# A change to a kernel

A Trainium2 kernel in raw Bass. Each change is traced through the code before it is run; then its result is given, and at the end why.

## The inputs

From the reference program:

~~~python
D_MODEL = 1024
BATCH = 1
SEQ = 1024
DEPTH = 1
DEC_BATCH = 8
DEC_SEQ = 8
PAST_LEN = 4096
PAGE_SIZE = 128
BRANCH_WIDTH = 512
N_BRANCH = 3
A_HEADS = 8
A_NOPE = 64
A_ROPE = 32
A_QK = A_NOPE + A_ROPE
A_VDIM = BRANCH_WIDTH // A_HEADS
KV_LORA = 256
Q_LORA = 384
ROPE_BASE = 10000.0
Q_BLOCK = 128
B_HEADS = 8
B_EXPAND = 128
B_VDIM = BRANCH_WIDTH // B_HEADS
B_FDIM = B_HEADS * B_EXPAND
HGRN_CHUNK = 32
N_MEM = 256
C_HEADS = 4
C_HDIM = BRANCH_WIDTH // C_HEADS
EPS = 1e-6
SPLITS = (Q_LORA, KV_LORA, A_ROPE, BRANCH_WIDTH, B_FDIM, B_FDIM, BRANCH_WIDTH, BRANCH_WIDTH,
          BRANCH_WIDTH, BRANCH_WIDTH, N_BRANCH * D_MODEL)
D_IN = sum(SPLITS)
kernel_name = "hybrid_mla_hgrn2_memxattn_gated_step"
_drawn_inputs = setup_inputs
def setup_inputs(seed: int = 0) -> dict:
    key = jax.random.key(seed)
    ks = jax.random.split(key, 24)
    f32 = jnp.float32
    n_pages = PAST_LEN // PAGE_SIZE
    n_used = DEC_BATCH * n_pages
    n_phys = n_used + n_used // 4
    def nrm(k, shape, sc):
        return jax.random.normal(k, shape, f32) * sc
    def gain(k, shape):
        return 1.0 + 0.1 * jax.random.normal(k, shape, f32)
    page_table = jax.random.permutation(ks[5], n_phys)[:n_used].reshape(DEC_BATCH, n_pages).astype(jnp.int32)
    return {
        "x_prompt": nrm(ks[0], (BATCH, SEQ, D_MODEL), 1.0),
        "x_sample": nrm(ks[1], (DEC_BATCH, DEC_SEQ, D_MODEL), 1.0),
        "mem_prompt": nrm(ks[2], (BATCH, N_MEM, D_MODEL), 1.0),
        "cache_kv_latent": nrm(ks[3], (DEPTH, n_phys, PAGE_SIZE, KV_LORA), 1.0),
        "cache_k_rope": nrm(ks[4], (DEPTH, n_phys, PAGE_SIZE, A_ROPE), 1.0),
        "page_table": page_table,
        "state_hgrn": nrm(ks[6], (DEPTH, DEC_BATCH, B_HEADS, B_EXPAND, B_VDIM), 0.5),
        "cache_mem_k": nrm(ks[7], (DEPTH, DEC_BATCH, N_MEM, C_HEADS, C_HDIM), 1.0),
        "cache_mem_v": nrm(ks[8], (DEPTH, DEC_BATCH, N_MEM, C_HEADS, C_HDIM), 1.0),
        "g_norm": gain(ks[9], (DEPTH, D_MODEL)),
        "w_in": nrm(ks[10], (DEPTH, D_MODEL, D_IN), D_MODEL ** -0.5),
        "g_q_lora": gain(ks[11], (DEPTH, Q_LORA)),
        "w_uq": nrm(ks[12], (DEPTH, Q_LORA, A_HEADS, A_QK), Q_LORA ** -0.5),
        "g_kv_lora": gain(ks[13], (DEPTH, KV_LORA)),
        "w_uk": nrm(ks[14], (DEPTH, KV_LORA, A_HEADS, A_NOPE), KV_LORA ** -0.5),
        "w_uv": nrm(ks[15], (DEPTH, KV_LORA, A_HEADS, A_VDIM), KV_LORA ** -0.5),
        "lb_logits": nrm(ks[16], (DEPTH + 1, B_FDIM), 1.0),
        "g_hgrn_out": gain(ks[17], (DEPTH, B_VDIM)),
        "g_mem_norm": gain(ks[18], (DEPTH, D_MODEL)),
        "w_mem_kv": nrm(ks[19], (DEPTH, D_MODEL, 2 * BRANCH_WIDTH), D_MODEL ** -0.5),
        "w_branch": nrm(ks[20], (DEPTH, N_BRANCH, BRANCH_WIDTH, D_MODEL), BRANCH_WIDTH ** -0.5),
        "w_out": nrm(ks[21], (DEPTH, D_MODEL, D_MODEL), D_MODEL ** -0.5),
        "g_final": gain(ks[22], (D_MODEL,)),
    }
def setup_inputs(seed=0):
    import zlib
    import numpy as np
    out = dict(_drawn_inputs(seed))
    spreads = {}
    factors = {'cache_kv_latent': 6.839,
     'cache_k_rope': 8.0,
     'g_q_lora': 8.0,
     'cache_mem_k': 5.263,
     'cache_mem_v': 4.138}
    for name, (base, spread) in spreads.items():
        noise = np.random.default_rng([zlib.crc32(name.encode()), seed]).standard_normal(out[name].shape)
        drawn = base * np.exp(spread * noise) if base else spread * noise
        out[name] = __import__('jax').numpy.asarray(drawn.astype(out[name].dtype))
    for name, factor in factors.items():
        out[name] = (out[name] * factor).astype(out[name].dtype)
    return out
~~~

## The kernel

This version passes the check below. Parts that the changes do not touch are left out, as marked.

~~~python
from contextlib import ExitStack
import concourse.bass as bass
from concourse import mybir
F32 = mybir.dt.float32
F32R = mybir.dt.float32r
I32 = mybir.dt.int32
BF16 = mybir.dt.bfloat16
ALU = mybir.AluOpType
ACT = mybir.ActivationFunctionType
AX = mybir.AxisListType
D = 1024
DC = D // 128
TP = 1024
NB, NS = 8, 8
TN = NB * NS
T = TP + TN
TILES = TP // 128
# ... lines 18 to 22 left out
HB, VB = 8, 64
# ... lines 24 to 28 left out
C_F, C_QB, C_I, C_ZB, C_QC, C_ZC, C_G = 1184, 2208, 3232, 3744, 4256, 4768, 5280
# ... lines 30 to 34 left out
    def __init__(self, eng, sem, base=0):
        self.eng, self.sem, self.base, self.n = eng, sem, base, 0
# ... lines 37 to 40 left out
def build(nc, x_prompt, x_sample, mem_prompt, lat_pool, rope_pool, page_table, state_in, mem_k, mem_v,
# ... lines 42 to 45 left out
    with ctx:
        WORDS = 53200
        with nc.sbuf_tensor("sb", [128, WORDS], F32) as sb:
# ... lines 49 to 58 left out
        def sem(name):
            sems.append(nc.alloc_semaphore(name))
            return sems[-1]
# ... lines 62 to 85 left out
        gate = keep.take(3 * 4, T)
# ... lines 87 to 140 left out
        tiles += [(x_sample.rearrange("b t d -> (b t) d"), TN, hT, TP, gn)]
# ... lines 142 to 288 left out
        def masked(high, x):
            return nc.vector.tensor_scalar(high.bitcast(I32), x.bitcast(I32), -4096, None, ALU.bitwise_and)
        def flat(w):
            return w.rearrange("p c e -> p (c e)")
# ... lines 293 to 303 left out
        s_z = [sem(f"gate_slab_loaded{i}") for i in range(3)]
# ... lines 305 to 314 left out
        with nc.Block() as block:
            @block.sync
            def _(sp):
                def first_gate(n):
                    sp.dma_start(gateRaw, w_cols[:, :, C_ZA + 128 * n:C_ZA + 128 * n + 128]).then_inc(s_z[n], 16)
# ... lines 320 to 342 left out
            def _(act):
# ... lines 344 to 347 left out
                def high_part(c):
                    act.wait_ge(s_hl, c + 1)
                    n = T if c < DC else DC * 128
                    nc.scalar.copy(highStageR[c % 2][:, 0:n], highStage[c % 2][:, 0:n]).then_inc(s_hh, 1)
# ... lines 352 to 355 left out
                for n, (dst, _, _) in enumerate(chunk_dst):
# ... lines 357 to 361 left out
                    for x, src in zip(token_pieces(dst), spans(4 * (n % 2), rows, r0)):
                        ins = nc.scalar.copy(x, src)
# ... lines 364 to 369 left out
                def memory(n):
                    act.wait_ge(s_mkv, n + 1)
                    nc.scalar.copy((mkNat if n < 2 else mvNat)[:, n % 2, :], bank(3 + 4 * (n % 2))).then_inc(s_mkv_ev, 1)
# ... lines 373 to 377 left out
                for i in range(1, TILES, 2):
                    act.wait_ge(s_nt, i + 1)
                    nc.scalar.copy(natural[i], bank(4 + i % 4, n=KVL + ROPE)).then_inc(s_nt_ev[1], 1)
            @block.vector
            def _(dve):
                chain = Chain(dve, s_v2)
                for c in range(DC):
                    if c >= 2:
                        dve.wait_ge(s_hd[c % 2], 32 * (c // 2))
                    masked(highStage[c % 2], hT[:, c, :]).then_inc(s_hm, 1)
                    dve.wait_ge(s_hm, c + 1)
                    nc.vector.tensor_tensor(lowStageR[c % 2], hT[:, c, :], highStage[c % 2], ALU.subtract).then_inc(s_hl, 1)
                for n in range(2):
                    dve.wait_ge(s_hd[n], 32 * DC // 2)
                    dve.wait_ge(s_z[n], 16)
                    high, low = highStage[n][:, 0:DC * 128], lowStageR[n][:, 0:DC * 128]
                    masked(high, flat(gateRaw)).then_inc(s_hm, 1)
                    dve.wait_ge(s_hm, DC + n + 1)
                    nc.vector.tensor_tensor(low, flat(gateRaw), high, ALU.subtract).then_inc(s_hl, 1)
# ... lines 397 to 416 left out
                chain.link(nc.vector.tensor_copy(ckvNewT, ckvT[:, :, TP:T]))
                nc.vector.tensor_copy(kpeNewT[0:32, :], kT[64:96, TP:T]).then_inc(s_kpe, 1)
# ... lines 419 to 484 left out
        oT = work.take(4, TP)
# ... lines 486 to 499 left out
        kT3 = [kT] + [work.take(TP) for _ in range(3)]
# ... lines 501 to 557 left out
        ITEMS4 = 16
        work = Arena(after_mem, after_attn_in)
        hHigh_at = work.at
        hLowR = [rounded(f"h_low{c}", c * T, 1, T)[:, 0, :] for c in range(DC)]
        hHighR = [rounded(f"h_high{c}", hHigh_at + c * T, 1, T)[:, 0, :] for c in range(DC)]
        high4_at = [after_prob, after_prob + DC * 128, after_oNat + DC * 128]
        low4_at = [after_hm - 2 * DC * 128, after_hm - DC * 128, after_oNat]
        zLow = [Arena(at, WORDS).take(DC, 128) for at in low4_at]
        zLowR = [rounded(f"gate_weights_low{i}", at, DC, 128) for i, at in enumerate(low4_at)]
        zHigh = [Arena(at, WORDS).take(DC, 128) for at in high4_at]
        zHighR = [rounded(f"gate_weights_high{i}", at, DC, 128) for i, at in enumerate(high4_at)]
        second_high_at = gate_at + 4 * T
        secondHighR = rounded("second_gate_weights_high", second_high_at, DC, 128)
        qc_at = WORDS - HC * T
        qcT = Arena(qc_at, WORDS).take(HC, T)
# ... lines 573 to 579 stand in the diff
        s_ze = sem("gate_evacuated")
        LAST_PAIR = STEPS3 * (PAIRS3 - 1)
        with nc.Block() as block:
            @block.sync
            def _(sp):
                for i in range(TILES + 1):
                    rows = 128 if i < TILES else TN
                    sp.wait_ge(s_nt_ev[i % 2], i // 2 + 1)
                    if i < TILES:
                        lat, pe_ = lat_p[0, 0, 128 * i:128 * i + 128, :], rope_p[0, 0, 128 * i:128 * i + 128, :]
                    else:
                        lat, pe_ = (a[0].rearrange("b t c -> (b t) c") for a in (lat_s, rope_s))
                    sp.dma_start(lat, natural[i][0:rows, 0:KVL]).then_inc(s_st, 16)
                    sp.dma_start(pe_, natural[i][0:rows, KVL:KVL + ROPE]).then_inc(s_st, 16)
                for c in range(DC):
                    sp.dma_start(hLowR[c].bitcast(F32), lD[:, c, :]).then_inc(s_hr, 16)
                for n in range(2):
                    sp.dma_start(flat(zLowR[n]).bitcast(F32), zD[1][:, n, :]).then_inc(s_hr, 16)
# ... lines 598 to 605 left out
                for n in range(2):
                    sp.dma_start(flat((zHighR[0], secondHighR)[n]).bitcast(F32), zD[0][:, n, :]).then_inc(s_hr, 16)
# ... lines 608 to 617 left out
            def _(act):
                def unit(m, v):
# ... lines 620 to 626 left out
                    elif u == U_QL:
                        act.wait_ge(s_u, UNITS * n + u + 1)
                        nc.scalar.copy(qLat[:, :, :, n, :],
                                       bank(b, n=128).rearrange("p (c b t) -> p c b t", c=2, b=NB)).then_inc(s_ua, 1)
                def low(g):
                    k = min(tile_of(g) + 1, 4) * 128
                    act.wait_ge(s_pt, g + 1)
                    nc.scalar.copy(probT[g % 4][:, 0:k], bank(4, n=k)).then_inc(s_pa, 1)
# ... lines 635 to 638 left out
                for j in range(TILES):
                    act.wait_ge(s_v, j + 1)
                    nc.scalar.copy(vAll[:, j, :], bank(V_BANK[j % 4])).then_inc(s_v_ev, 1)
# ... lines 642 to 661 left out
            def _(dve):
# ... lines 663 to 684 left out
                def rope_keep(n):
                    dve.wait_ge(s_qrot, n + 1)
                    src = qT3[n % 4][64:96, TP:T].rearrange("p (b t) -> p b t", b=NB)
# ... lines 688 to 700 left out
                def out(i):
                    m, j = i // TILES, TILES - 1 - i % TILES
                    dve.wait_ge(s_o, i + 1)
                    nc.vector.tensor_copy(oT[:, m, 128 * j:128 * j + 128], bank(6 + i % 2, n=128)).then_inc(s_oe, 1)
                dve.wait_ge(s_rot, 64)
                nc.vector.tensor_scalar(sinT[96:112, :], sinT[96:112, :], -1.0, None, ALU.mult).then_inc(s_sg3, 1)
                for copy3 in kT3[1:]:
                    nc.vector.tensor_copy(copy3[64:96, 0:TP], kT[64:96, 0:TP]).then_inc(s_kr3, 1)
# ... lines 709 to 744 left out
            def _(pe):
                def unit(m, v):
# ... lines 747 to 769 left out
                    else:
                        wait_unit_out(pe, n, U_WT)
                        wait_unit_out(pe, n, U_Q[-1])
                        for c in range(2):
                            mm = nc.tensor.matmul(bank(b, at=TN * c, n=TN), wkT_h[0:NOPE, c, :],
                                                  qT3[n % 4][0:NOPE, TP:T], start=True, stop=True,
                                                  skip_group_check=True)
                    mm.then_inc(s_u, 1)
                def scores(g):
# ... lines 779 to 787 left out
                    slot = 2 * (g % 2)
                    for b in range(2):
# ... lines 790 to 793 left out
                        mm = nc.tensor.matmul(bank(slot + b, n=cols), q[0:QK, 128 * j:128 * j + 128],
                                              k[0:QK, 512 * b:512 * b + cols], start=True, stop=diag >= 512)
                        if diag < 512:
                            mm = nc.tensor.matmul(bank(slot + b, at=diag, n=128), identB, causalB,
# ... lines 798 to 863 left out
        out4 = [gate[:, n, :] for n in range(8)] + [qcT[:, h, :] for h in range(HC)] + [gate[:, n, :] for n in range(8, 12)]
        def gate_weights(eng, n):
            c0 = first4[n // 4] + 128 * (n % 4)
            eng.dma_start(zLow[n % 3], w_cols[:, :, c0:c0 + 128]).then_inc(s_z[n % 3], 16)
        with nc.Block() as block:
            @block.sync
            def _(sp):
                for n in range(2, ITEMS4):
                    if n >= 3:
                        sp.wait_ge(s_zc, n - 2)
                    gate_weights(sp, n)
                sp.wait_ge(s_hf, 1)
                for b in range(R4):
# ... lines 877 to 906 stand in the diff
                    act.wait_ge(s_zc, n + 1)
                    for x, src in zip(token_pieces(out4[n]), spans(4 * (n % 2))):
                        if 8 <= n < 12:
                            ins = nc.scalar.activation(x, src, ACT.Copy, scale=SCALE_C)
                        else:
                            ins = nc.scalar.activation(x, src, ACT.Silu)
                    ins.then_inc(s_ze, 1)
            @block.tensor
# ... lines 915 to 922 stand in the diff
                        w_high, w_low = secondHighR if n == 1 else zHighR[n % 3], zLowR[n % 3]
                        for part, (w, x) in enumerate(((w_high, high), (w_high, low), (w_low, high))):
                            for s, (t0, tn) in enumerate(TOKEN_SPANS):
                                mm = nc.tensor.matmul(bank(4 * (n % 2) + s, n=tn), w[:, c, :], x[:, t0:t0 + tn],
                                                      start=c == 0 and part == 0, stop=c == DC - 1 and part == 2)
                        if n == ITEMS4 - 1 and c == KEYS_OVER - 1:
                            mm.then_inc(s_hf, 1)
                    mm.then_inc(s_zc, 1)
        work = Arena(base, WORDS)
        LSLOTS = 6
        HS = HA * NS
        G = 8
        PAIRS = NB // 2
# ... lines 936 to 982 left out
        def gather(pool, j):
            p, g, slot = j // G, j % G, j % LSLOTS
            for a in range(2):
                rows = rows_of_page[:, G * (2 * p + a) + g:G * (2 * p + a) + g + 1]
                pool.indirect_dma_start(out=lat[slot][:, a, :], out_offset=None, in_=lat_rows,
                                        in_offset=bass.IndirectOffsetOnAxis(ap=rows, axis=0)).then_inc(s_kv[slot], 16)
                pool.indirect_dma_start(out=rop[slot][:, a, :], out_offset=None, in_=rope_rows,
                                        in_offset=bass.IndirectOffsetOnAxis(ap=rows, axis=0)).then_inc(s_kv[slot], 16)
        work = Arena(after_attn_in, qc_at)
        pc = work.take(3, M)
        pcT = work.take(2, 2, TP)
# ... lines 994 to 1029 left out
        def at_step(q, place):
            return {"maximum": 12, "exponentials": 13, "turn": 14, "turned": 15, "attend": 16, "normalise": 18,
                    "output": 19, "gate": 20}[place] + 12 * q
# ... lines 1033 to 1036 left out
        with nc.Block() as block:
# ... lines 1038 to 1051 left out
            def _(act):
                def turned(n):
# ... lines 1054 to 1057 left out
                    nc.scalar.copy(pcT[:, h % 2, :, 128 * j:128 * j + 128],
                                   bank(4, n=256).rearrange("p (c q) -> p c q", c=2)).then_inc(s_cte, 1)
                def keys(u):
# ... lines 1061 to 1064 left out
                    nc.scalar.copy(dst, bank(5)).then_inc(s_kte, 1)
# ... lines 1066 to 1093 left out
            def _(dve):
# ... lines 1095 to 1101 left out
                def gated(h):
                    dve.wait_ge(s_co, h + 1)
                    g = gate[:, 8 + h, 0:TP]
                    nc.vector.tensor_tensor(g, ps[:, 0:TP], g, ALU.mult).then_inc(s_cg, 1)
                def new_tokens(n, q):
# ... lines 1107 to 1122 left out
                    elif n == at_step(q, "gate"):
                        dve.wait_ge(s_nf, q + 1)
                        for h in range(HC):
                            g = gate[:, 8 + h, TP + 32 * q:TP + 32 * q + 32].rearrange("p (r t) -> p r t", r=R4)
                            o = bank(7 - q).rearrange("p (h r g t) -> p h r g t", h=HC, r=R4, g=HC)[:, h, :, h, :]
                            nc.vector.tensor_tensor(g, o, g, ALU.mult)
                for n in range(NQ):
# ... lines 1130 to 1133 left out
                    if n == 0:
                        dve.wait_ge(s_qx0, 1)
                        for hx in range(HC):
                            nc.vector.tensor_copy(qx[:, hx, :, NS * hx:NS * hx + NS],
                                                  qcT[:, hx, TP:T].rearrange("p (b t) -> p b t", b=NB)).then_inc(s_qx, 1)
# ... lines 1139 to 1273 left out
        with nc.Block() as block:
            @block.sync
            def _(sp):
# ... lines 1277 to 1282 left out
                sp.dma_start(spill[:, 4:8, :], gate[:, 8:12, :]).then_inc(s_spill, 16)
                sp.dma_start(spill[:, 0:4, 0:TP], gate[:, 0:4, 0:TP]).then_inc(s_spill, 16)
# ... lines 1285 to 1289 left out
                sp.dma_start(spill[:, 0:4, TP:T], aNew).then_inc(s_spill, 16)
# ... lines 1291 to 1306 left out
            def _(act):
                for k in range(STEPS + 1):
                    if k - 1 in FIRST_SPLITS:
                        i = FIRST_SPLITS.index(k - 1)
                        act.wait_ge(s_il0, i + 1)
                        nc.scalar.copy(vHighR[i], vHigh[i]).then_inc(s_ih0, 1)
# ... lines 1313 to 1326 left out
                    if k + 1 < STEPS and not is_new(k + 1):
                        j = group_of(k + 1)
                        for c in range(2):
                            act.wait_ge(s_t, 5 * j + c + 1)
                            nc.scalar.copy(latT[:, 0, c, :], bank(c)).then_inc(s_la, 1)
                        act.wait_ge(s_t, 5 * j + 5)
                        nc.scalar.copy(ropT.rearrange("p a t -> p (a t)"), bank(0, n=256)).then_inc(s_la, 1)
            @block.vector
            def _(dve):
# ... lines 1336 to 1385 left out
                nc.vector.tensor_copy(aNew, gate[:, 0:4, TP:T]).then_inc(s_an, 1)
                for k in range(STEPS + 2):
                    if k in FIRST_SPLITS:
# ... lines 1389 to 1391 left out
                        masked(vHigh[i], v).then_inc(s_im0, 1)
                        dve.wait_ge(s_im0, i + 1)
                        nc.vector.tensor_tensor(vLowR[i], v, vHigh[i], ALU.subtract).then_inc(s_il0, 1)
# ... lines 1395 to 1422 left out
            def _(pe):
                def turn(k):
                    j = group_of(k)
                    slot = j % LSLOTS
                    pe.wait_ge(s_kv[slot], 64 * (j // LSLOTS) + 64)
                    for a in range(2):
                        for c in range(2):
                            for i in range(4):
                                mm = nc.tensor.transpose(bank(2 * a + c, at=128 * i, n=128),
                                                         lat[slot][:, a, KVL * i + 128 * c:KVL * i + 128 * c + 128], ident)
                            mm.then_inc(s_t, 1)
                    pe.wait_ge(s_la, 3 * j + 1)
                    for a in range(2):
                        mm = nc.tensor.transpose(bank(0, at=128 * a, n=128), rop[slot][:, a, :], ident)
# ... lines 1437 to 1476 left out
                def attend(k):
# ... lines 1478 to 1485 left out
                    else:
                        slot = group_of(k) % LSLOTS
                        for i in range(4):
                            for a in range(2):
                                mm = nc.tensor.matmul(bank(7, HS, n=KVL, r0=HS * a), pt[:, i, HS * a:HS * a + HS],
                                                      lat[slot][:, a, KVL * i:KVL * i + KVL], start=i == 0, stop=i == 3,
# ... lines 1492 to 1553 left out
        vN = nc.dram_tensor("values", [TP, BW], F32, kind="Internal").ap()
# ... lines 1555 to 1568 left out
        with nc.Block() as block:
            @block.sync
            def _(sp):
# ... lines 1572 to 1580 left out
                for a, c0 in enumerate((C_F, C_QB)):
                    sp.dma_start(wfq[:, a], w_cols[:, :, c0:c0 + 128]).then_inc(s_wfq[a], 16)
# ... lines 1583 to 1587 left out
            def _(act):
                for i in (2, 3):
                    act.wait_ge(s_il, i - 1)
                    nc.scalar.copy(vHighR[i], vHigh[i]).then_inc(s_ih, 1)
                act.wait_ge(s_lm, 2)
                nc.scalar.activation(lt[:, 1:3, :], lt[:, 1:3, :], ACT.Exp).then_inc(s_le, 1)
                for a in range(2):
                    act.wait_ge(s_qlw, a + 1)
                    nc.scalar.copy(flat(wfqHighR[a]), flat(wfqHigh[:, a])).then_inc(s_qh, 1)
                for i in range(TILES + 1):
                    rows = 128 if i < TILES else TN
                    act.wait_ge(s_vp, i + 1)
                    nc.scalar.copy(vB[0:rows, i, :], bank(i % 8, rows)).then_inc(s_ve, 1)
            @block.vector
            def _(dve):
                chain = Chain(dve, s_v7)
                for i in (2, 3):
                    masked(vHigh[i], vslab[:, 2 * i:2 * i + 2, :]).then_inc(s_im, 1)
                    dve.wait_ge(s_im, i - 1)
                    nc.vector.tensor_tensor(vLowR[i], vslab[:, 2 * i:2 * i + 2, :], vHigh[i], ALU.subtract).then_inc(s_il, 1)
# ... lines 1608 to 1618 left out
                for a in range(2):
                    nc.vector.tensor_tensor(lt[:, 1 + a, :], lg[:, a, :], lt[:, 0, :], ALU.subtract).then_inc(s_lm, 1)
# ... lines 1621 to 1626 left out
                chain.link(nc.vector.tensor_tensor(lbv, lt[:, 4, :], lt[:, 1, :], ALU.subtract))
                nc.vector.tensor_scalar(lbc, lbv, -1.0, 1.0, ALU.mult, ALU.add).then_inc(s_v7, 1)
                for a in range(2):
                    dve.wait_ge(s_wfq[a], 16)
                    masked(flat(wfqHigh[:, a]), flat(wfq[:, a])).then_inc(s_qm, 1)
                    dve.wait_ge(s_qm, a + 1)
                    nc.vector.tensor_tensor(flat(wfqLowR[a]), flat(wfq[:, a]), flat(wfqHigh[:, a]), ALU.subtract)\
# ... lines 1634 to 1659 left out
        prod = [None] + [work.take((T if lv <= 3 else TP) >> lv) for lv in range(1, 8)]
# ... lines 1661 to 1671 left out
        ORDER = (1, 0, 2)
# ... lines 1673 to 1724 left out
        def tokens_of(lv):
            return T if lv <= 3 else TP
# ... lines 1727 to 1730 left out
        with nc.Block() as block:
            @block.sync
            def _(sp):
                def load_next(n, a):
                    if n < HB:
                        c0 = (C_F, C_QB)[a] + 128 * n
                    else:
                        c0 = C_G + D * ORDER[2 * (n - HB) + a]
                    sp.wait_ge(s_g, 2 * n - 1 + a)
                    sp.dma_start(wfq[:, a], w_cols[:, :, c0:c0 + 128]).then_inc(s_wfq[a], 16)
# ... lines 1741 to 1782 left out
            def _(act):
                def weights(n, a):
                    act.wait_ge(s_qlw, 2 * n + a + 1)
                    nc.scalar.copy(flat(wfqHighR[a]), flat(wfqHigh[:, a])).then_inc(s_qh, 1)
# ... lines 1787 to 1790 left out
                def gather_left(h, lv):
                    m = 1 << (lv - 1)
                    act.wait_ge(s_uk, 7 * h + lv - 1)
                    nc.scalar.copy(kL.rearrange("p (b r) -> p b r", r=m), pairs(kB[h % 2], m, TP)[:, :, 0, :]).then_inc(s_kl, 1)
                def keep_output(h):
# ... lines 1796 to 1799 left out
                    dst = oR[64 * hh:64 * hh + 64, 0:TP].rearrange("p (j a t) -> p a j t", a=2, t=128)
                    for a in range(2):
                        nc.scalar.copy(dst[:, a], bank(7, 64, r0=64 * a).rearrange("p (j t) -> p j t", t=128))\
                            .then_inc(s_oe8, 1)
                    nc.scalar.copy(oR[64 * hh:64 * hh + 64, TP:T], bank(6, 64, n=TN)).then_inc(s_oe8, 1)
# ... lines 1805 to 1812 left out
                for n in range(HB + 1):
# ... lines 1814 to 1823 left out
                    if runs:
                        weights(n, 1)
# ... lines 1826 to 1834 left out
                    if runs:
# ... lines 1836 to 1840 left out
                        for b in range(NB):
                            ins = nc.scalar.activation(sDec[:, b, :], s0[:, b, :], ACT.Copy,
                                                       scale=prod[3][:, (TP >> 3) + b:(TP >> 3) + b + 1])
# ... lines 1844 to 1846 left out
                        nc.scalar.copy(attC[:, 6].rearrange("p j t -> p (j t)"), bank(level_bank(7), n=256)).then_inc(s_c7, 1)
                        act.wait_ge(s_kn, n)
                        nc.scalar.copy(kN.rearrange("p j k -> p (j k)"), ps[:, 3 * 512:5 * 512]).then_inc(s_kne, 1)
                        nc.scalar.copy(kNs[0:TN, :], bank(5, TN, n=128)).then_inc(s_kne, 1)
                    weights(n + 1, 0)
# ... lines 1852 to 1856 left out
                for i in range(2):
                    act.wait_ge(s_fl, i + 1)
                    nc.scalar.copy(flat(firstHighR[i]), flat(firstHigh[:, i])).then_inc(s_fh, 1)
# ... lines 1860 to 1864 left out
            def _(dve):
# ... lines 1866 to 1876 left out
                def normalise(p):
                    dve.wait_ge(s_sp8, p + 1)
                    nc.vector.tensor_tensor(oR[:, 0:TP], oR[:, 0:TP], ps[:, 3 * 512:5 * 512], ALU.mult).then_inc(s_on8, 1)
                    nc.vector.tensor_tensor(oR[:, TP:T], oR[:, TP:T], bank(5, at=384, n=TN), ALU.mult).then_inc(s_on8, 1)
                def gated(p):
                    dve.wait_ge(s_on8, 2 * p + 2)
                    g = gate[:, 4 + p, :]
                    nc.vector.scalar_tensor_tensor(g, oR, gho, g, ALU.mult, ALU.mult).then_inc(s_og8, 1)
                def weights(n, a):
                    dve.wait_ge(s_wfq[a], 16 * n + 16)
                    masked(flat(wfqHigh[:, a]), flat(wfq[:, a])).then_inc(s_qm, 1)
                    dve.wait_ge(s_qm, 2 * n + a + 1)
                    nc.vector.tensor_tensor(flat(wfqLowR[a]), flat(wfq[:, a]), flat(wfqHigh[:, a]), ALU.subtract)\
                        .then_inc(s_qlw, 1)
                def first_weights():
                    dve.wait_ge(s_fw, 32)
                    dve.wait_ge(s_av, HB - 1)
                    for i in range(2):
                        masked(flat(firstHigh[:, i]), flat(firstLow[:, i])).then_inc(s_fm, 1)
                        dve.wait_ge(s_fm, i + 1)
                        nc.vector.tensor_tensor(flat(firstLowR[i]), flat(firstLow[:, i]), flat(firstHigh[:, i]), ALU.subtract)\
# ... lines 1898 to 1947 left out
                weights(1, 0)
                for n in range(1, HB + 1):
                    h, p = n - 1, norm_pair(n)
                    for lv in range(8):
# ... lines 1952 to 1960 left out
                        if lv == 1:
                            weights(n, 1)
# ... lines 1963 to 1966 left out
                        if lv == 6:
                            weights(n + 1, 0)
# ... lines 1969 to 1988 left out
            def _(pe):
# ... lines 1990 to 2004 left out
                def level(h, lv):
                    n = h + 1
                    q, k = qB[h % 2], kB[h % 2]
                    if lv == 0:
# ... lines 2009 to 2014 left out
                        nc.tensor.matmul(bank(5, TN, 256, TN), k[:, TP:T], q[:, TP:T], start=True, stop=True)
# ... lines 2016 to 2028 left out
                    if lv <= 3:
                        nc.tensor.matmul(bank(b, TN, 256, TN), k[:, TP:T], q[:, TP:T], start=True, stop=True)
# ... lines 2031 to 2076 left out
                def turn_keys(h):
# ... lines 2078 to 2081 left out
                    nc.tensor.transpose(bank(5, TN, n=128), k[:, TP:T], ident).then_inc(s_kn, 1)
# ... lines 2083 to 2090 left out
                def output(h):
# ... lines 2092 to 2096 left out
                    for b in range(NB):
                        nc.tensor.matmul(bank(6, VB, NS * b, NS), s0[:, b, :], q[:, TP + NS * b:TP + NS * b + NS],
# ... lines 2099 to 2146 left out
        ITEMS = 3 * DC
# ... lines 2148 to 2158 left out
        wLow = [Arena(at, WORDS).take(DC + 4, 128) for at in w_low_at]
        wHigh = [Arena(at, WORDS).take(DC + 4, 128) for at in w_high_at]
        wLowR = [rounded(f"weights_low{i}", at, DC + 4, 128) for i, at in enumerate(w_low_at)]
        wHighR = [rounded(f"weights_high{i}", at, DC + 4, 128) for i, at in enumerate(w_high_at)]
        lows = {0: [chunk_at[i] for i in (0, 1, 2, 3)], 2: [chunk_at[i] for i in (17, 18, 19, 8)]}
        highs = {1: [chunk_at[i] for i in (4, 5, 6, 7)], 2: [chunk_at[i] for i in (9, 10, 11, 12)],
                 0: [chunk_at[i] for i in (13, 14, 15, 16)]}
        raw = {br: [Arena(at, WORDS).take(HALF) for at in lows[br]] for br in lows}
        high = {br: [Arena(at, WORDS).take(HALF) for at in highs[br]] for br in highs}
        lowR = {br: [rounded(f"activations_low{br}{j}", at, 1, HALF)[:, 0, :] for j, at in enumerate(lows[br])] for br in lows}
        highR = {br: [rounded(f"activations_high{br}{j}", at, 1, HALF)[:, 0, :] for j, at in enumerate(highs[br])]
                 for br in highs}
        recLowR = [rounded(f"activations_low1{j}", gate_at + (4 + j) * T, 1, T)[:, 0, :] for j in range(4)]
        laterLow = [Arena(gate_at + (4 + 2 * i) * T, gate_end).take(4, 128) for i in range(2)]
        laterHigh = [Arena(gate_at + (5 + 2 * i) * T, gate_end).take(4, 128) for i in range(2)]
        laterLowR = [rounded(f"turn_weights_low{i}", gate_at + (4 + 2 * i) * T, 4, 128) for i in range(2)]
        laterHighR = [rounded(f"turn_weights_high{i}", gate_at + (5 + 2 * i) * T, 4, 128) for i in range(2)]
        s_wg = [sem(f"merge_weights_loaded{i}") for i in range(3)]
        s_wt = [sem(f"turn_weights_loaded{i}") for i in range(2)]
# ... lines 2178 to 2184 stand in the diff
        s_xm = sem("activation_high_masked")
        s_xl = sem("activation_low_ready")
        s_xh = sem("activation_split")
        s_gp = sem("merge_gate_projected")
        s_gs = sem("merge_gate_ready")
        s_bp = sem("branch_projected")
        s_bt = sem("branch_term")
        s_ba = sem("branch_summed")
        EARLY = 4
        early_low = [(2 * c + x) * T for c in range(EARLY) for x in range(2)]
        early_high = [gate_at + (i if i < 4 else i + 4) * T for i in range(2 * EARLY)]
        late_low = [chunk_at[0] + D * i for i in range(DC - EARLY)]
        late_high = [w_high_at[1] + D * i for i in range(3)] + [w_low_at[1]]
        wo = [[Arena(early_low[2 * c + x], WORDS).take(512) for x in range(2)] for c in range(EARLY)]
# ... lines 2199 to 2258 left out
        def split_index(k):
            return sum(in_slot(x) for x in range(k))
        def loads_of(k):
            return sum(1 if x == 2 else 2 for x in range(k + 1) if in_slot(x) and slot_of(x) == slot_of(k))
# ... lines 2263 to 2273 left out
        with nc.Block() as block:
            @block.sync
            def _(sp):
                def branch_rows(br, d):
                    return w_branch[0, br].rearrange("(c p) e -> p c e", p=128)[:, :, 128 * d:128 * d + 128]
                def load(k):
                    half, d, i = where(k)
                    br, slot = ORDER[i], slot_of(k)
                    before = [x for x in range(k) if in_slot(x) and slot_of(x) == slot]
                    if before:
                        sp.wait_ge(s_bp, before[-1] + 1)
                    if k > 2:
                        c0 = C_G + D * br + 128 * d
                        sp.dma_start(wLow[slot][:, 0:DC, :], w_cols[:, :, c0:c0 + 128]).then_inc(s_wg[slot], 16)
                    sp.dma_start(wLow[slot][:, DC:DC + 4, :], branch_rows(br, d)).then_inc(s_wg[slot], 16)
# ... lines 2289 to 2336 left out
                for n in range(4):
                    sp.wait_ge(s_yst[n], 16 * len(range(n, NTT, 4)))
            @block.vector
            def _(dve):
                def split(half, br):
                    if half:
                        dve.wait_ge(s_bp, ITEMS - 2 + ORDER.index(br))
                    for j in range(4):
                        n = chunk_index(half, br, j)
                        if br == 1:
                            x, low = gate[:, 4 + j, of_half(half)], recLowR[j][:, of_half(half)]
                        else:
                            dve.wait_ge(s_raw[br][j], 16 * half + 16)
                            x, low = raw[br][j], lowR[br][j]
# ... lines 2351 to 2365 stand in the diff
                        masked(flat(laterHigh[i]), flat(laterLow[i])).then_inc(s_tm, 1)
                        dve.wait_ge(s_tm, i + 1)
                        nc.vector.tensor_tensor(flat(laterLowR[i]), flat(laterLow[i]), flat(laterHigh[i]), ALU.subtract)\
                            .then_inc(s_tl, 1)
                def consume(k):
                    half, d, i = where(k)
                    dve.wait_ge(s_bp, k + 1)
                    if has_gate(k):
                        dve.wait_ge(s_gs, gates_through(k))
                    if i == 0:
                        out = yT[:, d, of_half(half)]
                    else:
                        out = term[:, i - 1, :]
                        if 16 * half + 2 * d + i - 2 > 0:
                            dve.wait_ge(s_ba, 16 * half + 2 * d + i - 2)
                    src = two(ps[:, 2048 * (k % 2) + 1024:2048 * (k % 2) + 2048])[:, :, 0:HS2]
                    nc.vector.tensor_tensor(two(out), src, two(gate_of(k)), ALU.mult).then_inc(s_bt, 1)
                def output_weights(p):
                    c, x = p // 2, p % 2
                    dve.wait_ge(s_wo[c][x], 16)
                    masked(woHigh[c][x], wo[c][x]).then_inc(s_om, 1)
                    dve.wait_ge(s_om, p + 1)
                    nc.vector.tensor_tensor(woLowR[c][x], wo[c][x], woHigh[c][x], ALU.subtract).then_inc(s_ol2, 1)
                def split_first():
                    dve.wait_ge(s_bp, ITEMS + 2)
                    dve.wait_ge(s_ba, 2 * DC)
                    for i in range(2):
                        y = yT[:, 4 * i:4 * i + 4, 0:128]
                        masked(y0High[i], y).then_inc(s_ym, 1)
                        dve.wait_ge(s_ym, i + 1)
                        nc.vector.tensor_tensor(y0LowR[i], y, y0High[i], ALU.subtract).then_inc(s_yl, 1)
                def split_y(i):
# ... lines 2398 to 2405 left out
                    r, n = tile_rows[i], (i - 1) % 2
                    y = yT[:, :, 128 * i:128 * i + r]
                    masked(yHigh[n][:, :, 0:r], y).then_inc(s_ym, 1)
                    dve.wait_ge(s_ym, i + 2)
                    nc.vector.tensor_tensor(yLowR[n][:, :, 0:r], y, yHigh[n][:, :, 0:r], ALU.subtract).then_inc(s_yl, 1)
                def finish(i):
                    r = tile_rows[i]
                    m = small[0:r, 16 + i:17 + i]
                    dve.wait_ge(s_sq11, i + 1)
                    nc.vector.tensor_scalar(m, small[0:r, i:i + 1], 1.0 / D, EPS, ALU.mult, ALU.add).then_inc(s_ms11, 1)
                    dve.wait_ge(s_rt11, i + 1)
                    nc.vector.reciprocal(m, m).then_inc(s_ri11, 1)
                    dve.wait_ge(s_ri11, i + 1)
# ... lines 2419 to 2445 stand in the diff
                        split_y(1)
# ... lines 2447 to 2454 stand in the diff
                        if p < 2 * EARLY:
                            output_weights(p)
                for p in range(2 * DC - 4, 2 * DC):
                    output_weights(p)
                split_y(2)
                dve.wait_ge(s_gf, 16)
                for i in range(NTT):
                    if i >= 1 and i + 2 < NTT:
                        split_y(i + 2)
                    r = tile_rows[i]
                    dve.wait_ge(s_xr[i % 2], 16 * (i // 2 + 1))
                    dve.wait_ge(s_y, i + 1)
                    if i >= 4:
                        dve.wait_ge(s_yst[i % 4], 16 * (i // 4))
                    nc.vector.tensor_tensor(res[i % 4][0:r], ps[0:r, 1024 * (i % 2):1024 * (i % 2) + D], xr[i % 2][0:r],
                                            ALU.add).then_inc(s_res, 1)
                    if i:
                        finish(i - 1)
                finish(NTT - 1)
            @block.gpsimd
# ... lines 2475 to 2482 stand in the diff
                    if i == 0:
                        return
                    pool.wait_ge(s_bt, k + 1)
                    if 16 * half + 2 * d + i - 1 > 0:
                        pool.wait_ge(s_ba, 16 * half + 2 * d + i - 1)
                    y = yT[:, d, of_half(half)]
                    nc.gpsimd.tensor_tensor(y, y, term[:, i - 1, :], ALU.add).then_inc(s_ba, 1)
                add(1)
                pool.wait_ge(s_wl, 2)
                low(4)
                for k in range(2, ITEMS - 3):
                    add(k)
                    low(k + 3)
                low(ITEMS + 2)
                add(ITEMS - 2)
                low(ITEMS + 3)
                add(ITEMS - 1)
                low(ITEMS + 4)
                add(ITEMS + 1)
                for k in range(ITEMS + 2, 2 * ITEMS):
                    add(k)
                    if k + 3 < 2 * ITEMS:
                        low(k + 3)
            @block.scalar
            def _(act):
                def split(half, br):
                    for j in range(4):
                        act.wait_ge(s_xl, chunk_index(half, br, j) + 1)
# ... lines 2511 to 2518 stand in the diff
                        nc.scalar.copy(flat(laterHighR[i]), flat(laterHigh[i])).then_inc(s_th, 1)
                def gate_ready(k):
                    act.wait_ge(s_gp, gates_through(k))
                    if has_gate(k - 2):
                        act.wait_ge(s_bt, k - 1)
                    src = two(ps[:, 2048 * (k % 2):2048 * (k % 2) + 1024])[:, :, 0:HS2]
                    nc.scalar.activation(two(sg[k % 2]), src, ACT.Sigmoid).then_inc(s_gs, 1)
                def output_weights(p):
                    c, x = p // 2, p % 2
                    act.wait_ge(s_ol2, p + 1)
                    nc.scalar.copy(woHighR[c][x], woHigh[c][x]).then_inc(s_oh, 1)
                split(0, 1)
                prepare(2)
                split(0, 0)
                gate_ready(2)
                prepare(3)
                split(0, 2)
                gate_ready(3)
                prepare(4)
                for k in range(4, ITEMS):
                    if k + 1 < ITEMS:
                        prepare(k + 1)
# ... lines 2541 to 2544 left out
                prepare(ITEMS + 2)
                split(1, 0)
                prepare(ITEMS + 3)
                split(1, 2)
                prepare(ITEMS + 4)
                for k in range(ITEMS + 2, 2 * ITEMS):
                    if ITEMS + 4 < k + 1 < 2 * ITEMS:
                        prepare(k + 1)
                    gate_ready(k)
                    if k == ITEMS + 4:
                        for i in range(2):
                            act.wait_ge(s_yl, i + 1)
                            nc.scalar.copy(y0HighR[i], y0High[i]).then_inc(s_yh, 1)
# ... lines 2558 to 2560 left out
                def split_y(i):
                    r, n = tile_rows[i], (i - 1) % 2
                    act.wait_ge(s_yl, i + 2)
                    nc.scalar.copy(yHighR[n][:, :, 0:r], yHigh[n][:, :, 0:r]).then_inc(s_yh, 1)
# ... lines 2565 to 2569 left out
                split_y(2)
                for i in range(NTT):
                    if i >= 1 and i + 2 < NTT:
                        split_y(i + 2)
                    r = tile_rows[i]
                    act.wait_ge(s_res, i + 1)
                    if i:
                        act.wait_ge(s_sq11, i)
                    nc.scalar.activation(sqr[0:r, :], res[i % 4][0:r], ACT.Square, accum_out=small[0:r, i:i + 1])\
                        .then_inc(s_sq11, 1)
                    act.wait_ge(s_ms11, i + 1)
                    nc.scalar.activation(small[0:r, 16 + i:17 + i], small[0:r, 16 + i:17 + i], ACT.Sqrt).then_inc(s_rt11, 1)
            @block.tensor
            def _(pe):
# ... lines 2584 to 2590 stand in the diff
                    for c in range(DC):
                        for part, (w, x) in enumerate(((high8, hHigh8R[c]), (high8, hLowR[c]), (low, hHigh8R[c]))):
                            for s in range(2):
                                t0 = HALF * half + HS2 * s
                                mm = nc.tensor.matmul(bank(4 * (k % 2) + s, n=HS2), w[:, c, :], x[:, t0:t0 + HS2],
                                                      start=c == 0 and part == 0, stop=c == DC - 1 and part == 2)
                    mm.then_inc(s_gp, 1)
                def branch_product(k):
                    half, d, i = where(k)
                    br, slot = ORDER[i], slot_of(k)
# ... lines 2601 to 2607 stand in the diff
                    else:
                        low, high4 = firstLowR[i], firstHighR[i]
                    if k >= 2:
                        pe.wait_ge(s_bt, k - 1)
                    for c in range(4):
                        if d == 0:
                            pe.wait_ge(s_xh, chunk_index(half, br, c) + 1)
                        xl = recLowR[c][:, of_half(half)] if br == 1 else lowR[br][c]
                        xh = highR[br][c]
                        for part, (w, x) in enumerate(((high4, xh), (high4, xl), (low, xh))):
                            for s in range(2):
                                mm = nc.tensor.matmul(bank(4 * (k % 2) + 2 + s, n=HS2), w[:, c, :],
                                                      x[:, HS2 * s:HS2 * s + HS2],
                                                      start=c == 0 and part == 0, stop=c == 3 and part == 2)
# ... lines 2622 to 2663 left out
_OUTS = [(1, TP, D), (NB, NS, D), (1, 1, TP, KVL), (1, 1, TP, ROPE), (1, 1, HB, 128, VB),
         (1, 1, M, HC, EC), (1, 1, M, HC, EC), (1, NB, NS, KVL), (1, NB, NS, ROPE), (1, NB, HB, 128, VB)]
def constants():
# ... lines 2667 to 2670 left out
    pos = np.concatenate([np.arange(TP), np.tile(past + np.arange(NS), NB)]).astype(np.float32)
# ... lines 2672 to 2689 left out
    return {"c_ident": np.eye(128, dtype=np.float32), "c_ones": np.ones((128, 128), np.float32), "c_rot": swap,
# ... lines 2691 to 2694 left out
            "c_bmask": own.T.copy(), "c_vmask": own}
# ... lines 2696 to 2711 left out
~~~

## The check

Each version is built for the chip and then run in the instruction-level simulator with its race detector on. The run must end, and the outputs must be finite and agree with the reference within bounds. A version can fail by a data race, a semaphore race, a deadlock, NaN or inf, wrong values, a read of memory that it has not written, or a refusal by the build. The simulator fills memory that was never written with NaN and refuses most reads of bytes that still belong to an earlier tile.

## Change 1, to the kernel above

~~~diff
--- before.py
+++ after.py
@@ -573,7 +573,6 @@
         assert high4_at[1] + DC * 128 <= after_ahead <= qc_at
         SCALE_C = float(EC) ** -0.5
         s_hr = sem("h_parts_back")
-        s_zm = sem("gate_weight_high_masked")
         s_zl = sem("gate_weight_low_ready")
         s_zh = sem("gate_weight_split")
         s_zc = sem("gate_projected")
@@ -877,30 +876,24 @@
                     request_keys(sp, b)
             @block.vector
             def _(dve):
-                def weights(n):
-                    dve.wait_ge(s_z[n % 3], 16 * (n // 3 + 1))
-                    if n >= 3:
-                        dve.wait_ge(s_zc, n - 2)
-                    masked(flat(zHigh[n % 3]), flat(zLow[n % 3])).then_inc(s_zm, 1)
-                for n in range(2, ITEMS4):
-                    weights(n)
-                    if 6 <= n < 10:
-                        i = n - 6
-                        dve.wait_ge(s_ze, 4)
-                        nc.vector.tensor_tensor(gate[:, i, 0:TP], oT[:, i, :], gate[:, i, 0:TP], ALU.mult)
+                dve.wait_ge(s_ze, 4)
+                for i in range(4):
+                    nc.vector.tensor_tensor(gate[:, i, 0:TP], oT[:, i, :], gate[:, i, 0:TP], ALU.mult)
             @block.gpsimd
             def _(pool):
                 def weights(n):
-                    pool.wait_ge(s_zm, n - 1)
-                    nc.gpsimd.tensor_tensor(flat(zLowR[n % 3]), flat(zLow[n % 3]), flat(zHigh[n % 3]), ALU.subtract)\
+                    pool.wait_ge(s_zh, n - 1)
+                    nc.gpsimd.tensor_tensor(flat(zLowR[n % 3]), flat(zLow[n % 3]), flat(zHighR[n % 3]).bitcast(F32), ALU.subtract)\
                         .then_inc(s_zl, 1)
                 for n in range(2, ITEMS4):
                     weights(n)
             @block.scalar
             def _(act):
                 def weights(n):
-                    act.wait_ge(s_zl, n - 1)
-                    nc.scalar.copy(flat(zHighR[n % 3]), flat(zHigh[n % 3])).then_inc(s_zh, 1)
+                    act.wait_ge(s_z[n % 3], 16 * (n // 3 + 1))
+                    if n >= 3:
+                        act.wait_ge(s_zc, n - 2)
+                    nc.scalar.copy(flat(zHighR[n % 3]), flat(zLow[n % 3])).then_inc(s_zh, 1)
                 for n in range(ITEMS4):
                     if n + 2 < ITEMS4:
                         weights(n + 2)
@@ -915,8 +908,7 @@
             def _(pe):
                 for n in range(ITEMS4):
                     if n >= 2:
-                        pe.wait_ge(s_zh, n - 1)
-                    if n >= 2:
+                        pe.wait_ge(s_zl, n - 1)
                         pe.wait_ge(s_ze, n - 1)
                     for c in range(DC):
                         low, high = hLowR[c], hHighR[c]
@@ -2178,7 +2170,6 @@
         s_tm = sem("turn_weight_high_masked")
         s_tl = sem("turn_weight_low_ready")
         s_th = sem("turn_weight_split")
-        s_wm = sem("weight_high_masked")
         s_wl = sem("weight_low_ready")
         s_wh = sem("weight_split")
         s_raw = {br: [sem(f"branch_reloaded{br}{j}") for j in range(4)] for br in lows}
@@ -2351,15 +2342,12 @@
                         masked(high[br][j], x).then_inc(s_xm, 1)
                         dve.wait_ge(s_xm, n + 1)
                         nc.vector.tensor_tensor(low, x, high[br][j], ALU.subtract).then_inc(s_xl, 1)
-                def prepare(k, low_too=False):
+                def prepare(k):
                     slot, n = slot_of(k), split_index(k)
-                    dve.wait_ge(s_wg[slot], 16 * loads_of(k))
                     c0 = DC if k == 2 else 0
-                    masked(flat(wHigh[slot][:, c0:DC + 4]), flat(wLow[slot][:, c0:DC + 4])).then_inc(s_wm, 1)
-                    if low_too:
-                        dve.wait_ge(s_wm, n + 1)
-                        nc.vector.tensor_tensor(flat(wLowR[slot][:, c0:DC + 4]), flat(wLow[slot][:, c0:DC + 4]),
-                                                flat(wHigh[slot][:, c0:DC + 4]), ALU.subtract).then_inc(s_wl, 1)
+                    dve.wait_ge(s_wh, n + 1)
+                    nc.vector.tensor_tensor(flat(wLowR[slot][:, c0:DC + 4]), flat(wLow[slot][:, c0:DC + 4]),
+                                            flat(wHighR[slot][:, c0:DC + 4]).bitcast(F32), ALU.subtract).then_inc(s_wl, 1)
                 def turn_weights():
                     for i in range(2):
                         dve.wait_ge(s_wt[i], 16)
@@ -2419,27 +2407,21 @@
                     nc.vector.scalar_tensor_tensor(res[i % 4][0:r], res[i % 4][0:r], m, gfin[0:r, :], ALU.mult,
                                                    ALU.mult).then_inc(s_fin, 1)
                 split(0, 1)
-                prepare(2, True)
+                prepare(2)
                 split(0, 0)
                 consume(0)
-                prepare(3, True)
+                prepare(3)
                 consume(1)
                 split(0, 2)
-                prepare(4)
-                for k in range(2, ITEMS - 3):
+                for k in range(2, ITEMS - 2):
                     consume(k)
-                    prepare(k + 3)
-                consume(ITEMS - 3)
                 split(1, 1)
                 turn_weights()
-                prepare(ITEMS + 2)
                 consume(ITEMS - 2)
                 split(1, 0)
-                prepare(ITEMS + 3)
                 consume(ITEMS - 1)
                 split(1, 2)
                 consume(ITEMS)
-                prepare(ITEMS + 4)
                 consume(ITEMS + 1)
                 for k in range(ITEMS + 2, 2 * ITEMS):
                     if k == 2 * ITEMS - 1:
@@ -2447,8 +2429,6 @@
                         for p in range(2 * EARLY, 2 * DC - 4):
                             output_weights(p)
                     consume(k)
-                    if k + 3 < 2 * ITEMS:
-                        prepare(k + 3)
                     if k == ITEMS + 3:
                         split_first()
                     for p in pieces_at(k):
@@ -2475,8 +2455,8 @@
             def _(pool):
                 def low(k):
                     slot, n = slot_of(k), split_index(k)
-                    pool.wait_ge(s_wm, n + 1)
-                    nc.gpsimd.tensor_tensor(flat(wLowR[slot]), flat(wLow[slot]), flat(wHigh[slot]), ALU.subtract)\
+                    pool.wait_ge(s_wh, n + 1)
+                    nc.gpsimd.tensor_tensor(flat(wLowR[slot]), flat(wLow[slot]), flat(wHighR[slot]).bitcast(F32), ALU.subtract)\
                         .then_inc(s_wl, 1)
                 def add(k):
                     half, d, i = where(k)
@@ -2511,8 +2491,8 @@
                         nc.scalar.copy(highR[br][j], high[br][j]).then_inc(s_xh, 1)
                 def prepare(k):
                     slot, c0 = slot_of(k), DC if k == 2 else 0
-                    act.wait_ge(s_wl, split_index(k) + 1)
-                    nc.scalar.copy(flat(wHighR[slot][:, c0:DC + 4]), flat(wHigh[slot][:, c0:DC + 4])).then_inc(s_wh, 1)
+                    act.wait_ge(s_wg[slot], 16 * loads_of(k))
+                    nc.scalar.copy(flat(wHighR[slot][:, c0:DC + 4]), flat(wLow[slot][:, c0:DC + 4])).then_inc(s_wh, 1)
                 def turn_weights():
                     for i in range(2):
                         act.wait_ge(s_tl, i + 1)
@@ -2584,7 +2564,7 @@
                 def gate_product(k):
                     half, slot = k // ITEMS, slot_of(k)
                     if k > 2:
-                        pe.wait_ge(s_wh, split_index(k) + 1)
+                        pe.wait_ge(s_wl, split_index(k) + 1)
                     if has_gate(k - 2):
                         pe.wait_ge(s_gs, gates_through(k - 2))
                     low, high8 = (wfqLowR[0], wfqHighR[0]) if k == 2 else (wLowR[slot], wHighR[slot])
@@ -2601,7 +2581,7 @@
                     if in_slot(k):
                         low, high4 = wLowR[slot][:, DC:DC + 4], wHighR[slot][:, DC:DC + 4]
                         if k == 2:
-                            pe.wait_ge(s_wh, 1)
+                            pe.wait_ge(s_wl, 1)
                     elif half:
                         low, high4 = laterLowR[i], laterHighR[i]
                         pe.wait_ge(s_th, i + 1)
~~~

### Trace

1. The diff, in order.
 - Stage 4 drops `s_zm`.
 - DVE `weights(n)` goes. Its four products into `gate[:, 0:4, 0:TP]` now follow one `s_ze >= 4`.
 - Pool `weights(n)` waits `s_zh` and subtracts `zHighR` viewed as F32.
 - ACT `weights(n)` waits `s_z` and `s_zc`, then copies `zLow` into `zHighR`.
 - PE waits `s_zl` in place of `s_zh`.
 - The merge stage drops `s_wm`. DVE `prepare` remains for k=2 and 3, waits `s_wh`, and subtracts `wHighR`.
 - Pool `low` waits `s_wh`. ACT `prepare` waits `s_wg` and copies `wLow`.
 - PE waits `s_wl`.

2. Do stage 4's first trips line up? For n=2, SP loads `zLow[2]`, and ACT waits `s_z[2] >= 16`. ACT's copy makes `s_zh` 1. Pool waits `n - 1` = 1 and raises `s_zl` to 1. PE waits `s_zl >= 1`. For n=3, ACT waits `s_z[0] >= 32`: the first 16 belong to item 0's load in the earlier block, the next to SP's reload. It also waits `s_zc >= 1`. These counts agree.

3. Can slot reuse lose a reader?
 - Middle item n=8 uses slot 2. SP reloads after `s_zc >= 6`, when item 5 is finished. ACT waits `s_z[2] >= 48` and `s_zc >= 6`.
 - Pool's item 5 subtraction preceded PE's item 5 through `s_zl`, so its read of `zHighR[2]` is over too.
 - Last item n=15, slot 0: `s_z[0] >= 96`, `s_zc >= 13`; Pool waits 14; PE waits `s_zl >= 14`.
 - PE no longer waits `s_zh`, but Pool waited for `s_zh` before raising `s_zl`, so the ACT write is ordered through Pool.

4. Does ACT block itself? At iteration n it runs `weights(n + 2)`, needing `s_zc >= n`. The preceding evacuation already needed that value. Pool needs only ACT's copy, and PE needs `s_zl` plus `s_ze >= n - 1`, supplied by earlier evacuations. No circular wait arises.

5. Do the DVE products lose cover? `out4[0:4]` is `gate[:, 0:4]`, and the fourth `s_ze` follows those evacuations. Later items write gate rows 4 upwards or `qcT`. The old products also sat before the mask of item 10, hence before PE's last item and `s_hf`. That order has gone, so SP's `request_keys` after `s_hf` is no longer formally behind the reads of `oT`. Does its destination overlap `oT`? `s_hf` fires at `c == KEYS_OVER - 1`, the release point of leading h chunks, which must be disjoint from `oT` while the h chunks and `oT` are both live. The exact destination and the span of any remainder are in omitted lines. No printed line shows an overlap.

6. Are the new operands legal? The high view is SBUF F32R read as F32, four bytes to four bytes. Pool touches no PSUM. `flat` of `[:, 8:12]` is a contiguous 512-word run for k=2, otherwise 1536 words; both source views and the output have that shape. ACT writes the rounded-name buffer before any reader. PE receives both rounded operands, written by ACT and by Pool or DVE.

7. Is splitting without the mask numerically wrong? ACT computes FP32 internally and a Copy holds no spline approximation. The rounded destination supplies the stored high value, and subtraction uses those stored bits. Rounding may go upwards, which only changes the sign of the low part. Then high plus low still represents the original, apart from rounding the small remainder. The Trainium skill does not say how F32R storage rounds; an unrounded store would give a zero low part, not a large error.

8. Can merge startup deadlock? DVE `split(0, 1)` feeds ACT. ACT `prepare(2)` waits the single branch load and makes `s_wh` 1; DVE makes `s_wl` 1. ACT then runs `split(0, 0)`, `gate_ready(2)`, `prepare(3)`. DVE meanwhile does `consume(0)` and waits for `s_wh >= 2`. Gate 2 uses `wfqHighR[0]` and waits on no new slot. The original ACT order puts `split(0, 2)` after `gate_ready(2)`, so PE must run gate 2 ahead of branch 2. Gate 2 therefore does not need DVE to pass `prepare(3)`. ACT reaches the copy, and DVE makes `s_wl` 2.

9. Is shared `s_wl` safe? DVE increments it at indices 0 and 1. Pool's `pool.wait_ge(s_wl, 2)` precedes `low(4)`, whose wait is `s_wh >= 3`. Later increments come from Pool alone. PE's waits 1 and 2 cannot be met by Pool.

10. Could Pool's new dependence on ACT close a cycle?
 - Middle k=10: Pool does `add(7)` and then `low(10)`. ACT prepares 10 after `gate_ready(8)`, which needs consume 6 through `s_bt >= 7`. None needs `add(8)`.
 - At the turn, `low(26)` precedes `add(22)`. Consume 22 waits `s_ba >= 13`, met by `add(19)`; consume 23 waits 14, met by `add(20)`. DVE can reach `split(1, 0)`, whose ACT counterpart leads to `prepare(27)`; `split(1, 2)` leads to `prepare(28)`.
 - Consume 25 waits 15, met by `add(22)` after `low(26)`.
 - At the end, `low(47)` follows `add(44)`, while ACT prepares 47 after `gate_ready(45)`. Of the consumes, that gate needs none after consume 43, through `s_bt`.

11. Is `wHighR` overwritten early? SP's `load(k)` waits the slot's previous `s_bp`, and ACT waits `s_wg[slot] >= 16 * loads_of(k)`. Thus previous products and their subtractions are complete. Initial addresses are omitted; `prepare(3)` still comes after gate 2. Output-weight buffers over slot 1 follow PE completion through DVE's consume waits on `s_bp`.

12. The riskiest new access is the read of `zHighR` or `wHighR` as F32 while ACT produces it; `s_zh` or `s_wh` closes it, and `s_zl` or `s_wl` carries both writers to PE. The lost `oT` order in step 5 leaves some doubt, as do the first high-slot addresses. No printed fault is established, so the forecast is a pass.

Verdict before the run: it passes the check (chance of passing: 80 in 100).

### Result

The version passed the check. It also gave the right result on a Trainium2 chip.

## Why change 1 passed

A near version read memory that it had not written, or went out of bounds:

~~~text
RuntimeError: Attempt to read data for sbuf tensor sb (id: 6) accessed memory that's potentially conflicting with
  - gate_weights_high2 (line 55, 
~~~

From that version to this one:

~~~diff
--- before.py
+++ after.py
@@ -884,5 +884,5 @@
                 def weights(n):
                     pool.wait_ge(s_zh, n - 1)
-                    nc.gpsimd.tensor_tensor(flat(zLowR[n % 3]), flat(zLow[n % 3]), flat(zHigh[n % 3]), ALU.subtract)\
+                    nc.gpsimd.tensor_tensor(flat(zLowR[n % 3]), flat(zLow[n % 3]), flat(zHighR[n % 3]).bitcast(F32), ALU.subtract)\
                         .then_inc(s_zl, 1)
                 for n in range(2, ITEMS4):
@@ -2348,5 +2348,5 @@
                     dve.wait_ge(s_wh, n + 1)
                     nc.vector.tensor_tensor(flat(wLowR[slot][:, c0:DC + 4]), flat(wLow[slot][:, c0:DC + 4]),
-                                            flat(wHigh[slot][:, c0:DC + 4]), ALU.subtract).then_inc(s_wl, 1)
+                                            flat(wHighR[slot][:, c0:DC + 4]).bitcast(F32), ALU.subtract).then_inc(s_wl, 1)
                 def turn_weights():
                     for i in range(2):
@@ -2457,5 +2457,5 @@
                     slot, n = slot_of(k), split_index(k)
                     pool.wait_ge(s_wh, n + 1)
-                    nc.gpsimd.tensor_tensor(flat(wLowR[slot]), flat(wLow[slot]), flat(wHigh[slot]), ALU.subtract)\
+                    nc.gpsimd.tensor_tensor(flat(wLowR[slot]), flat(wLow[slot]), flat(wHighR[slot]).bitcast(F32), ALU.subtract)\
                         .then_inc(s_wl, 1)
                 def add(k):
~~~

The riskiest point is which name reads the high half. ACT now writes the whole rounded value with `nc.scalar.copy(flat(zHighR[n % 3]), flat(zLow[n % 3]))`. With the DVE mask gone, nothing in this stage writes those bytes as `zHigh`, a plain view of `sb`.

The near version's Pool still read `flat(zHigh[n % 3])`. Its message says a read of `sb` conflicts with `gate_weights_high2`, which is `zHighR[2]`. Slot 2 fits the first item, n=2 (the item is likely; the message names only the tensor). The deciding rule comes from the message and the checker: most reads of bytes last written under a rounded tensor's name must be made under that name. The passing line reads `flat(zHighR[n % 3]).bitcast(F32)`, the same tensor under another dtype.

In the kernel before the change, `masked(flat(zHigh[n % 3]), ...)` wrote `zHigh` afresh, and Pool's subtraction came before ACT's copy into `zHighR`.

Order also holds: ACT raises `s_zh`, Pool waits `n - 1` on it and raises `s_zl`, and PE waits `s_zl`. The `wHigh` reads in hunks 2 and 3 have the same form; their failure was not run, since the run stopped earlier.

The trace in hindsight. The forecast was right. Step 6 decided it, with "ACT writes the rounded-name buffer before any reader" and the high view read as F32; step 12 named that same read as the riskiest access. Step 5 rested on a guess about omitted addresses ("must be disjoint"), and step 11 on omitted initial addresses. The simulator pass settles both doubts for the simulator, and the correct chip output agrees with it. Step 7's doubt about F32R rounding is settled only as far as the result staying within bounds.

To carry over. When a change removes the instruction that wrote a buffer through its plain view and leaves only a writer through an aliasing rounded tensor, check that every later read uses the rounded tensor's name, bitcast if needed, and is ordered after the new writer.
